# A change to a kernel

A Trainium2 kernel in raw Bass. Each change is traced through the code before it is run; then its result is given, and at the end why.

## The inputs

From the reference program:

~~~python
D_MODEL = 1024
BATCH = 1
SEQ = 256
DEPTH = 1
HEAD_DIM = 64
N_HEADS_MOBA = 8
N_HEADS_SB = 8
D_MOBA = N_HEADS_MOBA * HEAD_DIM
D_SB = N_HEADS_SB * HEAD_DIM
D_MIX = D_MOBA + D_SB
MOBA_BLOCK = 256
MOBA_TOPK = 3
MOBA_Q_CHUNK = 128
SB_Q_BLOCK = 128
REL_BUCKETS = 32
REL_MAX_DIST = 128
PEER_HEADS = 8
PEER_N_KEYS = 128
PEER_N_EXPERTS = PEER_N_KEYS * PEER_N_KEYS
PEER_D_KEY = 256
PEER_TOPK = 16
PEER_TOKEN_CHUNK = 128
PLE_DIM = 256
EPS = 1e-6
kernel_name = "hybrid_moba_stickbreak_peer_layer"
_drawn_inputs = setup_inputs
def setup_inputs(seed: int = 0) -> dict:
    key = jax.random.key(seed)
    ks = jax.random.split(key, 20)
    f = jnp.float32
    nrm = lambda k, shape, s: jax.random.normal(k, shape, f) * s
    gain = lambda k, shape: 1.0 + 0.05 * jax.random.normal(k, shape, f)
    return {
        "x": nrm(ks[0], (BATCH, SEQ, D_MODEL), 1.0),
        "p": nrm(ks[1], (DEPTH, BATCH, SEQ, PLE_DIM), 1.0),
        "rel_bias": nrm(ks[2], (REL_BUCKETS, N_HEADS_MOBA), 0.5),
        "attn_norm": gain(ks[3], (DEPTH, D_MODEL)),
        "w_in": nrm(ks[4], (DEPTH, D_MODEL, 3 * D_MIX), D_MODEL ** -0.5),
        "q_norm": gain(ks[5], (DEPTH, HEAD_DIM)),
        "k_norm": gain(ks[6], (DEPTH, HEAD_DIM)),
        "out_norm_moba": gain(ks[7], (DEPTH, D_MOBA)),
        "out_norm_sb": gain(ks[8], (DEPTH, D_SB)),
        "w_out": nrm(ks[9], (DEPTH, D_MIX, D_MODEL), D_MIX ** -0.5),
        "ffn_norm": gain(ks[10], (DEPTH, D_MODEL)),
        "peer_query": nrm(ks[11], (DEPTH, D_MODEL, PEER_HEADS, PEER_D_KEY), D_MODEL ** -0.5),
        "peer_sub_keys": nrm(ks[12], (DEPTH, 2, PEER_N_KEYS, PEER_D_KEY // 2), (PEER_D_KEY // 2) ** -0.5),
        "peer_u": nrm(ks[13], (DEPTH, PEER_N_EXPERTS, D_MODEL), D_MODEL ** -0.5),
        "peer_v": nrm(ks[14], (DEPTH, PEER_N_EXPERTS, D_MODEL), PEER_HEADS ** -0.5),
        "ple_norm": gain(ks[15], (DEPTH, D_MODEL)),
        "w_ple_gate": nrm(ks[16], (DEPTH, D_MODEL, D_MODEL), D_MODEL ** -0.5),
        "w_ple": nrm(ks[17], (DEPTH, PLE_DIM, D_MODEL), PLE_DIM ** -0.5),
    }
def setup_inputs(seed=0):
    import zlib
    import numpy as np
    out = dict(_drawn_inputs(seed))
    spreads = {}
    factors = {'ple_norm': 8.0}
    for name, (base, spread) in spreads.items():
        noise = np.random.default_rng([zlib.crc32(name.encode()), seed]).standard_normal(out[name].shape)
        drawn = base * np.exp(spread * noise) if base else spread * noise
        out[name] = __import__('jax').numpy.asarray(drawn.astype(out[name].dtype))
    for name, factor in factors.items():
        out[name] = (out[name] * factor).astype(out[name].dtype)
    return out
~~~

## The kernel

This version passes the check below. Parts that the changes do not touch are left out, as marked.

~~~python
from contextlib import ExitStack
import numpy as np
import concourse.bass as bass
from concourse import mybir
P = 128
SEQ = 256
D = 1024
DC = D // P
TT = SEQ // P
HD = 64
NH = 8
REL = 32
N_KEYS = 128
TOPK = 16
PH = 8
PG = 2 * PH
PLE = 256
EPS = 1e-6
SCALE = HD ** -0.5
GW = 512
WARM = 2
FIRST_X = 4 * DC + SEQ
RING = 4
LEAD = 2
FIRST = 40
EXP_AT = 32
PICKS_AT = 36
ONES = 4
EARLY_ONES = 14
BLOCKS = ((0, 1, 16), (1, 3, 8), (4, 4, 4), (8, 8, 1))
PAIRS = sum(n * m for _, n, m in BLOCKS)
assert all(b < m for a0, n, m in BLOCKS for a in range(a0, a0 + n) for b in range(16 // (a + 1)))
SETS = SEQ // 4
PAIR = 2 * RING
N_PAIRS = (N_KEYS - FIRST) // PAIR
assert FIRST + PAIR * N_PAIRS == N_KEYS and 6 * (N_PAIRS - 1) < SETS <= 6 * N_PAIRS
END_PARTS = ((0, 0, 512, 4), (0, 512, 512, 5), (1, 0, 512, 6), (1, 512, 256, 7), (1, 768, 256, 4))
SCORE_BANKS = (4, 5, 6, 7, 0, 1, 2, 3)
TAB = 384
HI_AT, LO_AT = 48, 48
Q_M, K_M, Q_S, K_S, V_M, V_S = range(6)
OUT0, QUERY0, N_GROUPS = 6, 8, 12
def layer_program(nc, x, first, p_t, rel_bias, bucket_onehot, consts, qk_gain, w_in, w_out, w_query,
                  subkeys_t, u_chunks, v_chunks, w_gate, w_ple, out):
    f32, f32r, u32 = mybir.dt.float32, mybir.dt.float32r, mybir.dt.uint32
    ALU, ACT, AX = mybir.AluOpType, mybir.ActivationFunctionType, mybir.AxisListType
    ctx = ExitStack()
    with ctx:
# ... lines 49 to 54 left out
        ZONE = at
        BIG = ZONE + 4 * 13376
        assert BIG + 4 * P * SEQ <= nc.sbuf_usable_end
        def tile(name, shape, offset, dt=f32):
            return nc.alloc_sbuf_tensor_at(name, shape, dt, offset=offset)
        h = tile("h", [P, TT, D], where["h"])
        xt_hi_all = tile("xt_hi", [P, DC * SEQ + 64], where["xt_hi"], f32r)
# ... lines 62 to 73 left out
        UP = BIG + 4 * 24576
# ... lines 75 to 110 left out
        sb_sp = tile("sb_sp", [P, 2, 1536], ZONE + 4 * 5120)
        sb_w = tile("sb_w", [P, 2, 1536], ZONE + 4 * 8192)
        sp_hi = tile("sp_hi", [P, 2, 1536], ZONE + 4 * 8192, f32r)
        sp_lo = tile("sp_lo", [P, 2, 1536], ZONE + 4 * 5120, f32r)
        tri_r = tile("tri_r", [P, 2, P], ZONE + 4 * 4096, f32r)
        qkt_m = tile("qkt_m", [P, 8, SEQ], ZONE + 4 * 11264)
        xs = tile("xs", [P, TT, D], ZONE + 4 * 5120)
        tab_in = tile("tab_in", [REL + 1, TAB + NH], ZONE + 4 * 8192)
        tab_out = tile("tab_out", [NH, TAB], ZONE + 4 * 9216)
        warm = tile("warm", [P, 512], ZONE + 4 * 10240)
        first_raw = tile("first_raw", [P, 4 * DC + DC * (SEQ + GW)], UP)
        first_gain = first_raw[:, 0:4 * DC].rearrange("p (k c) -> p k c", k=4)
        first_pieces = first_raw[:, 4 * DC:].rearrange("p (c n) -> p c n", c=DC)
        xt_raw, first_w = first_pieces[:, :, 0:SEQ], first_pieces[:, :, SEQ:SEQ + GW]
        diag = tile("diag", [P, SEQ], ZONE + 4 * 10752)
        rstd_row = tile("rstd_row", [P, SEQ], ZONE + 4 * 11008)
        t_raw = tile("t_raw", [P, RING, D], ZONE)
        t_lo = tile("t_lo", [P, RING, D], ZONE, f32r)
        hit = tile("hit", [P, PH, TOPK, TOPK], ZONE + 4 * 4096)
        hot_i = tile("hot_i", [P, 2, 4, P], ZONE + 4 * 4096, f32r)
        hot_j = tile("hot_j", [P, 2, 4, 2, P], ZONE + 4 * (5120 + HI_AT), f32r)
        g_hi = tile("g_hi", [P, RING, SEQ], ZONE + 4 * 4096, f32r)
        g_lo = tile("g_lo", [P, RING, SEQ], ZONE + 4 * 5120, f32r)
        t_hi = tile("t_hi", [P, RING, D], ZONE + 4 * 7232, f32r)
        o = ZONE + 4 * 11328
        pick_t = tile("pick_t", [P, 3, SEQ], o); o += 4 * 768
        sk = tile("sk", [P, 2, N_KEYS], o); o += 4 * 256
        pick = tile("pick", [P, TT, 2, P], o); o += 4 * 512
        gate = tile("gate", [P, TT, PH, TOPK], o); o += 4 * 256
        ratio = tile("ratio", [P, SEQ], o); o += 4 * 256
        assert o <= BIG
        low = tile("low", [P, 2, 4, P], ZONE + 4 * 12096)
        gate_hi = tile("gate_hi", [P, SEQ], ZONE + 4 * 12096, f32r)
        gate_lo = tile("gate_lo", [P, SEQ], ZONE + 4 * 12352)
        pairs = [ctx.enter_context(nc.psum_tensor(f"pair{k}", [P, 4, 2, P], f32)) for k in range(2)]
        bank = [pairs[b // 2][:, 2 * (b % 2):2 * (b % 2) + 2, :, :].rearrange("p a b c -> p (a b c)")
                for b in range(4)] + [ctx.enter_context(nc.psum_tensor(f"bank{b}", [P, 512], f32))
                                      for b in range(4, 8)]
        table = nc.dram_tensor("bias_table", (NH, TAB), f32, kind="Internal")
        ple_kept = nc.dram_tensor("ple_kept", (P, TT, D), f32, kind="Internal")
        def xt_half(k, c):
            return half((4, 5, 6, 7)[c // 2] if k == 2 else (0, 1, 4, 5)[c // 2] if k == 1 else c // 2, c % 2)
        def end_t(tt, c):
            return bank[((0, 6, 7, 1), (2, 0, 1, 3))[tt][c // 2]][:, P * (c % 2):P * (c % 2 + 1)]
        def hid_bank(q):
            return bank[(4, 5, 6, 5)[q % RING]][:, 0:SEQ]
        weight_banks = (2, 3, 0, 1, 6, 7)
        def out_bank(g, part, tt):
            return [4, 6, 0, 2][2 * g + part] + tt
        def half(b, j):
            return bank[b][:, 256 * j:256 * (j + 1)]
        lanes = bank[7][:, 0:P]
        top_f = bank[7][:, P:P + PG * TOPK].rearrange("p (g k) -> p g k", g=PG)
        pos_m = bank[1][:, :].rearrange("p (n k) -> p n k", n=4)
        def sem(name):
            return ctx.enter_context(nc.semaphore(name))
        small_loaded, tab_loaded = sem("small_loaded"), sem("tab_loaded")
        x_loaded = [sem(f"x_loaded{tt}") for tt in range(TT)]
        first_x_loaded, gain_kept, qk_squared = sem("first_x_loaded"), sem("gain_kept"), sem("qk_squared")
        piece_loaded = [sem(f"piece_loaded{c}") for c in range(DC)]
        diag_ready, row_made, row_ready = sem("diag_ready"), sem("row_made"), sem("row_ready")
        columns_out, inverse_ready = sem("columns_out"), sem("inverse_ready")
        half_loaded, half_hi, half_lo = [sem("half_loaded0"), sem("half_loaded1")], sem("half_hi"), sem("half_lo")
        tab_made, tab_copied = sem("tab_made"), sem("tab_copied")
        tab_stored, bias_loaded = sem("tab_stored"), sem("bias_loaded")
        warm_ready = sem("warm_ready")
        w_loaded = [sem("w_loaded0"), sem("w_loaded1")]
        w_hi_ready, w_lo_ready, w_used = sem("w_hi_ready"), sem("w_lo_ready"), sem("w_used")
        quarter_loaded = [sem(f"quarter_loaded{b}") for b in range(4)]
        quarter_hi, quarter_lo = sem("quarter_hi"), sem("quarter_lo")
        w8_hi_ready, w8_lo_ready = sem("w8_hi_ready"), sem("w8_lo_ready")
        out_hi_ready, out_lo_ready = [sem("out_hi_ready0"), sem("out_hi_ready1")], [sem("out_lo_ready0"),
                                                                                    sem("out_lo_ready1")]
        out_lo_pool = sem("out_lo_pool")
        columns_half, norm2_ready = sem("columns_half"), sem("norm2_ready")
        v_tile_done, v_out = sem("v_tile_done"), sem("v_out")
        out_done = sem("out_done")
        squares_done, mean_ready, root_ready = sem("squares_done"), sem("mean_ready"), sem("root_ready")
        xs_ready, xt_done, xt_hi_ready, xt_lo_ready = (sem("xs_ready"), sem("xt_done"), sem("xt_hi_ready"),
                                                       sem("xt_lo_ready"))
        group_out = sem("group_out")
        qk_mean, qk_root, qk_normed = sem("qk_mean"), sem("qk_root"), sem("qk_normed")
        qkt_done, qkt_out = sem("qkt_done"), sem("qkt_out")
        z_done, z_softplus, sp_added, sp_masked = sem("z_done"), sem("z_softplus"), sem("sp_added"), sem("sp_masked")
        tri_ready, sp_split_hi, sp_split_lo = sem("tri_ready"), sem("sp_split_hi"), sem("sp_split_lo")
        cum_done, w_exp, w_masked = sem("cum_done"), sem("w_exp"), sem("w_masked")
        qk_done, qk_biased, s_shifted, s_exp = sem("qk_done"), sem("qk_biased"), sem("s_shifted"), sem("s_exp")
        pt_done, pt_out, pv_done, pv_out = sem("pt_done"), sem("pt_out"), sem("pv_done"), sem("pv_out")
        spv_done, spv_out = sem("spv_done"), sem("spv_out")
        h1_ready, query_ready, sk_loaded = sem("h1_ready"), sem("query_ready"), sem("sk_loaded")
        s_done, s_out = sem("s_done"), sem("s_out")
        t_loaded = [sem(f"t_loaded{q}") for q in range(RING)]
        t_hi_ready, t_lo_ready, t_lo_pool = sem("t_hi_ready"), sem("t_lo_ready"), sem("t_lo_pool")
        lanes_ready, ones_ready, late_used = sem("lanes_ready"), sem("ones_ready"), sem("late_used")
        table_row = sem("table_row")
        hid_done, gelu_done = sem("hid_done"), sem("gelu_done")
        hit_used = sem("hit_used")
        gate_shifted, gate_exp, picks_ready = sem("gate_shifted"), sem("gate_exp"), sem("picks_ready")
# ... lines 209 to 223 left out
        def u_lo(q, i):
            return t_lo_pool, RING * i + q + 1
        def used(n):
            if n < OUT0:
                return w_used, n + 1
            return (out_done, 4 * (n - OUT0 + 1)) if n < QUERY0 else (w_used, n + 1 - (QUERY0 - OUT0))
        def split_count(n):
            return n - 2 - 3 * (n > QUERY0)
        def split(n):
            pieces = {0: (quarter_lo, DC), 1: (quarter_lo, DC + 4), 2: (half_lo, 2), QUERY0: (w8_lo_ready, 4),
                      OUT0: (out_lo_ready[0], 1), OUT0 + 1: (out_lo_ready[1], 2)}
            return pieces.get(n, (w_lo_ready, split_count(n)))
        def w_source(n):
            if n < OUT0:
                return w_in[n]
            return w_out[n - OUT0] if n < QUERY0 else w_query[n - QUERY0]
        QSS, QRSTD = stats[:, 8:40], stats[:, 40:72]
        MX0, MX1, SUM = stats[:, 72:80], stats[:, 80:88], stats[:, 88:104]
        GSUM = stats[:, 104:120]
        def norm_stats(k):
            return [stats[:, 120 + 12 * k + 4 * q:124 + 12 * k + 4 * q] for q in range(3)]
        @block.sync
        def _(sp):
            for c in range(DC):
                cols = slice(FIRST_X if c == 0 else 4 * DC + (SEQ + GW) * c, 4 * DC + (SEQ + GW) * (c + 1))
                sp.dma_start(first_raw[:, cols], first[:, cols]).then_inc(piece_loaded[c], 16)
            for b in range(4):
# ... lines 251 to 258 left out
            def load_group(n):
                if n >= 2:
                    sp.wait_ge(*split(n - 2))
                if n - 2 == OUT0:
                    sp.wait_ge(out_lo_pool, 1)
                sp.dma_start(w_raw[:, n % 2, :, :], w_source(n)).then_inc(w_loaded[n % 2], 16)
# ... lines 265 to 288 left out
            def load_chunk(table, q, n):
                sp.dma_start(t_raw[:, q, :], table[bass.ds(n, 1)].rearrange("o p f -> (o p) f")
                             ).then_inc(t_loaded[q], 16)
# ... lines 292 to 298 left out
            def v_loads(first, last, gate_weights):
                with sp.Fori(first, last) as i:
                    if gate_weights:
                        sp.dma_start(wg_raw[:, bass.ds(i - first, 1), :].rearrange("p o n -> p (o n)"),
                                     w_gate[:, bass.ds(i - first, 1), :].rearrange("p o n -> p (o n)")
                                     ).then_inc(wg_loaded, 16)
                    for q in range(RING):
                        sp.wait_ge(v_used, RING * i + q - RING + 1)
                        load_chunk(v_chunks, q, RING * i + q)
# ... lines 308 to 319 left out
        def _(act):
            steps = [0]
            def link(ins):
                steps[0] += 1
                ins.then_inc(act_step, 1)
                act.wait_ge(act_step, steps[0])
            def split_group(n):
                act.wait_ge(w_loaded[n % 2], 16 * ((n - 1) // 2))
                if n >= 2:
                    act.wait_ge(*used(n - 2))
                nc.scalar.activation(w_hi[:, n % 2, :, :], w_raw[:, n % 2, :, :], ACT.Copy).then_inc(w_hi_ready, 1)
            def projection_weights_hi(g):
                act.wait_ge(w_loaded[(OUT0 + g) % 2], 16 * ((OUT0 + g - 1) // 2))
                act.wait_ge(*used(OUT0 + g - 2))
                nc.scalar.activation(w_hi[:, (OUT0 + g) % 2, :, :], w_raw[:, (OUT0 + g) % 2, :, :],
                                     ACT.Copy).then_inc(out_hi_ready[g], 1)
            def squares(k, c, tt, src, dump):
                ss = norm_stats(k)[0]
                nc.scalar.activation(dump, src, ACT.Square, accum_out=ss[:, c:c + 1]).then_inc(squares_done, 1)
            def root(k, first, last):
                _, ms, rstd = norm_stats(k)
                nc.scalar.activation(rstd[:, first:last], ms[:, first:last], ACT.Sqrt).then_inc(root_ready, 1)
            def transposed_hi(k, b, nth):
                act.wait_ge(xt_done, 4 * (k - 1) + nth + 1)
                for c in (2 * b, 2 * b + 1):
                    ins = nc.scalar.activation((xt_hi2 if k == 2 else xt_hi)[:, c, :], xt_half(k, c), ACT.Copy,
                                               scale=gain[:, k, c:c + 1])
                ins.then_inc(xt_hi_ready, 1)
            def out_of_psum(n):
                act.wait_ge(*used(n))
                b = 4 if n == Q_M else 6
                for q in range(2):
                    nc.scalar.activation(qk_nat[:, q, NH * n:NH * (n + 1), :].rearrange("p a b -> p (a b)"),
                                         bank[b + q][:, :], ACT.Copy,
                                         scale=norm_stats(0)[2][:, q:q + 1]).then_inc(group_out, 1)
# ... lines 355 to 377 left out
            def squared(n):
                act.wait_ge(group_out, TT * (n + 1))
                g = slice(NH * n, NH * (n + 1))
                nc.scalar.activation(square[:, :, g, :], qk_nat[:, :, g, :], ACT.Square).then_inc(qk_squared, 1)
            def third_half_hi(k):
                m = slice(256 * k, 256 * (k + 1))
                act.wait_ge(half_loaded[k], 16)
                nc.scalar.activation(w_hi[:, 0, :, m], w_raw[:, 0, :, m], ACT.Copy).then_inc(half_hi, 1)
# ... lines 386 to 431 left out
            def weights_out(b):
                act.wait_ge(pt_done, b + 1)
                if b >= 4:
                    act.wait_ge(pv_done, 1)
                nc.scalar.copy(probs_t[:, b % 4, :], bank[weight_banks[b]][:, :]).then_inc(pt_out, 1)
# ... lines 437 to 482 left out
            def ple_kept_of(u):
                act.wait_ge(ple_done, u + 1)
                tt, q = u // 2, u % 2
                nc.scalar.copy(ple[:, tt, 512 * q:512 * (q + 1)], bank[(0, 2, 1, 3)[u]][:, :]).then_inc(ple_out, 1)
# ... lines 487 to 495 left out
            def query_part(n):
                act.wait_ge(*used(QUERY0 + n))
                for q in range(2):
                    g = 4 * n + 2 * q
                    nc.scalar.copy(query[:, g:g + 2, :].rearrange("p a b -> p (a b)"),
                                   bank[2 * (n % 2) + q][:, :]).then_inc(query_ready, 1)
            def scores_out(n):
                for tt in range(TT):
                    u = TT * n + tt
                    act.wait_ge(s_done, u + 1)
                    nc.scalar.copy(scores[:, tt, 4 * n:4 * n + 4, :].rearrange("p a b -> p (a b)"),
                                   bank[SCORE_BANKS[u]][:, :]).then_inc(s_out, 1)
            query_part(0)
            split_group(10)
# ... lines 510 to 515 left out
            def table_hi(q, count):
                act.wait_ge(t_loaded[q % RING], 16 * count)
                nc.scalar.activation(t_hi[:, q % RING, :], t_raw[:, q % RING, :], ACT.Copy).then_inc(t_hi_ready, 1)
# ... lines 519 to 522 left out
            scores_out(3)
            act.wait_ge(s_out, 8)
            nc.scalar.copy(lanes, iota).then_inc(lanes_ready, 1)
            def u_steps(first, last):
                with act.Fori(first // RING, last // RING) as i:
                    for q in range(RING):
                        table_hi(q + LEAD, i + 1 + (q + LEAD) // RING)
                        act.wait_ge(hid_done, RING * i + q + 1)
                        nc.scalar.activation(slots[:, bass.ds(RING * i + q, 1), :].rearrange("p o t -> p (o t)"),
                                             hid_bank(q), ACT.Gelu).then_inc(gelu_done, 1)
            nc.scalar.preload_act_table(ACT.Gelu)
            def u_gelu(q, i):
                act.wait_ge(hid_done, RING * i + q + 1)
                nc.scalar.activation(slots[:, bass.ds(RING * i + q, 1), :].rearrange("p o t -> p (o t)"),
                                     hid_bank(q), ACT.Gelu).then_inc(gelu_done, 1)
            def ones(nth):
                late = slots[:, bass.ds(ONES * nth + FIRST, ONES), :]
                nc.scalar.activation(late.rearrange("p n (a b) -> p (n a) b", b=P),
                                     iota.unsqueeze(1).to_broadcast([P, 2 * ONES, P]), ACT.Relu, scale=0.0,
                                     bias=1.0).then_inc(ones_ready, 1)
# ... lines 543 to 549 left out
            for q in range(RING):
# ... lines 551 to 557 left out
                u_gelu(q, EXP_AT // RING)
            u_steps(EXP_AT + RING, FIRST)
            def hots_low(s, k):
                for q in range(4):
                    act.wait_ge(hot_hi_ready, 4 * s + q + 1)
                    ins = nc.scalar.activation(hot_j[:, k, q, 1, :], hot_j[:, k, q, 0, :].bitcast(f32), ACT.Copy,
                                               scale=ratio[:, bass.ds(4 * s + q, 1)])
                ins.then_inc(hots_ready, 1)
            def late_step(q, j, last=False):
                n, s = PAIR * j + FIRST + q, 6 * j + 3 * (q // RING) + q % RING
                if not (last and q == PAIR - 1):
                    table_hi(q + LEAD, 2 * j + FIRST // RING + 1 + (q + LEAD) // RING)
                else:
                    act.wait_ge(gated, SETS)
                    gated_hi(0, 0)
                    table_hi(q + LEAD, 2 * j + FIRST // RING + 1 + (q + LEAD) // RING)
                act.wait_ge(hid_done, n + 1)
                nc.scalar.activation(hid_bank(q), hid_bank(q), ACT.Gelu).then_inc(gelu_done, 1)
                if q % RING < 3 and not (last and s >= SETS):
                    k = (3 * (q // RING) + q % RING) % 2
                    act.wait_ge(gates_done, s + 1)
                    nc.scalar.copy(low[:, k, :, :], pairs[k][:, :, 1, :]).then_inc(low_out, 1)
                    if not (last and s + 1 >= SETS):
                        hots_low(s + 1, 1 - k)
            def gated_hi(k, n):
                src = slots[:, bass.ds(n, 1), :].rearrange("p o t -> p (o t)")
                nc.scalar.activation(g_hi[:, k, :], src, ACT.Copy).then_inc(g_hi_ready, 1)
# ... lines 585 to 588 left out
            for q in range(PAIR):
                late_step(q, N_PAIRS - 1, last=True)
            act.wait_ge(late_used, N_KEYS - FIRST)
            def v_step(q, i, skip=(), first=False):
                if q + 1 not in skip:
                    if not (first and q < RING - 1):
                        act.wait_ge(v_used, RING * i + q + 2 - RING)
                    gated_hi((q + 1) % RING, RING * i + q + 1)
                if q + LEAD not in skip:
                    table_hi(q + LEAD, i + 1 + (q + LEAD) // RING + N_KEYS // RING)
            def gate_weights_hi(c):
                act.wait_ge(wg_loaded, 16 * DC)
                at = bass.ds(c, 1)
                nc.scalar.activation(wg_hi[:, at, :], wg_raw[:, at, :], ACT.Copy).then_inc(wg_hi_ready, 1)
            for q in range(RING):
                v_step(q, 0, first=True)
            def v_steps(first, last):
                with act.Fori(first, last) as i:
                    for q in range(RING):
                        v_step(q, i)
# ... lines 609 to 633 left out
        def _(dve):
            steps = [0]
            def link(ins):
                steps[0] += 1
                ins.then_inc(dve_step, 1)
                dve.wait_ge(dve_step, steps[0])
            def split_group(n):
                dve.wait_ge(w_hi_ready, split_count(n))
                nc.vector.tensor_tensor(w_lo[:, n % 2, :, :], w_raw[:, n % 2, :, :],
                                        w_hi[:, n % 2, :, :].bitcast(f32), ALU.subtract).then_inc(w_lo_ready, 1)
            def mean(k, count, first, last, n):
                ss, ms, _ = norm_stats(k)
                dve.wait_ge(squares_done, count)
                nc.vector.tensor_scalar(ms[:, first:last], ss[:, first:last], 1.0 / n, EPS, ALU.mult,
                                        ALU.add).then_inc(mean_ready, 1)
            def inverse(k, count, first, last):
                rstd = norm_stats(k)[2]
                dve.wait_ge(root_ready, count)
                return nc.vector.reciprocal(rstd[:, first:last], rstd[:, first:last])
            def scaled(k, tt):
                nc.vector.tensor_scalar(xs[:, tt, :], h[:, tt, :], norm_stats(k)[2][:, tt:tt + 1], None,
                                        ALU.mult).then_inc(xs_ready, 1)
            def transposed_lo(k, b, nth):
                dve.wait_ge(xt_hi_ready, DC + 4 * (k - 1) + nth + 1)
                for c in (2 * b, 2 * b + 1):
                    nc.vector.scalar_tensor_tensor(out=(xt_lo2 if k == 2 else xt_lo)[:, c, :], in0=xt_half(k, c),
                                                   scalar=gain[:, k, c:c + 1],
                                                   in1=(xt_hi2 if k == 2 else xt_hi)[:, c, :].bitcast(f32),
                                                   op0=ALU.mult, op1=ALU.subtract).then_inc(xt_lo_ready, 1)
# ... lines 663 to 688 left out
            def sum_of_squares(n):
                dve.wait_ge(qk_squared, n + 1)
                g = slice(NH * n, NH * (n + 1))
                return nc.vector.tensor_reduce(QSS.rearrange("p (t g) -> p t g", t=TT)[:, :, g], square[:, :, g, :],
                                               AX.X, ALU.add)
            def third_half_lo(k):
                m = slice(256 * k, 256 * (k + 1))
                dve.wait_ge(half_hi, k + 1)
                nc.vector.tensor_tensor(w_lo[:, 0, :, m], w_raw[:, 0, :, m], w_hi[:, 0, :, m].bitcast(f32),
                                        ALU.subtract).then_inc(half_lo, 1)
# ... lines 699 to 708 left out
            def columns_scaled(g, n, src):
                nc.vector.tensor_tensor(qkt_s[:, g:g + n, :], src.rearrange("p (a t) -> p a t", a=n),
                                        rstd_row[:, :].unsqueeze(1).to_broadcast([P, n, SEQ]),
                                        ALU.mult).then_inc(columns_out, 1)
# ... lines 713 to 724 left out
            def value_out(g, tt):
                if tt:
                    dve.wait_ge(*used(V_M + g))
                else:
                    dve.wait_ge(v_tile_done, g + 1)
                nc.vector.tensor_scalar(v_all[:, tt, 512 * g:512 * (g + 1)], bank[6 + tt][:, :],
                                        norm_stats(0)[2][:, tt:tt + 1], None, ALU.mult).then_inc(v_out, 1)
# ... lines 732 to 744 left out
            def biased(r, dst, first, n, s_from):
                dve.wait_ge(qk_done, r + 1)
                for e in range(2):
                    a, b = first + e, first + e + 2 * n - 1
                    ins = nc.vector.scalar_tensor_tensor(
                        out=dst[:, a:b:2, :], scalar=SCALE,
                        in0=bank[[6, 0, 6][r] + e][:, :].rearrange("p (a b) -> p a b", a=n),
                        in1=skew[:, a:b:2, 0:SEQ - s_from][:, :, ::-1], op0=ALU.mult, op1=ALU.add)
                ins.then_inc(qk_biased, 1)
            def shifted(r, s, mx, n):
                dve.wait_ge(qk_biased, r + 1)
                link(nc.vector.tensor_reduce(mx, s, AX.X, ALU.max))
                for k in range(0, mx.shape[1], 4):
                    nc.vector.tensor_tensor(s[:, k:k + 4, :], s[:, k:k + 4, :],
                                            mx[:, k:k + 4].unsqueeze(2).to_broadcast([P, 4, n]),
                                            ALU.subtract).then_inc(s_shifted, 1)
# ... lines 761 to 770 left out
            def projection_weights_lo(g, part):
                dve.wait_ge(out_hi_ready[g], 1)
                k, c = (OUT0 + g) % 2, slice(4 * part, 4 * part + 4)
                nc.vector.tensor_tensor(w_lo[:, k, c, :], w_raw[:, k, c, :], w_hi[:, k, c, :].bitcast(f32),
                                        ALU.subtract).then_inc(out_lo_ready[g], 1)
            def attended(tt):
                dve.wait_ge(pv_done, tt + 1)
                r = SUM[:, 8 * tt:8 * tt + 8].unsqueeze(2).to_broadcast([P, NH, HD])
                nc.vector.tensor_tensor(o_nat[:, tt, 0:512].rearrange("p (a b) -> p a b", a=NH),
                                        bank[2 + tt][:, :].rearrange("p (a b) -> p a b", a=NH), r,
                                        ALU.mult).then_inc(pv_out, 1)
# ... lines 782 to 793 left out
            def projected(g, tt, part):
                if g:
                    dve.wait_ge(out_done, 6 + 2 * tt - part)
                cols = slice(512 * g, 512 * g + 512)
                ins = nc.vector.scalar_tensor_tensor(out=h[:, tt, cols], in0=bank[out_bank(g, part, tt)][:, :],
                                                     scalar=r_out[:, 2 * part + tt:2 * part + tt + 1],
                                                     in1=h[:, tt, cols], op0=ALU.mult, op1=ALU.add)
                if part:
                    link(ins)
                else:
                    ins.then_inc(h1_ready, 1)
            def ninth_lo(q):
                dve.wait_ge(w8_hi_ready, q // 2 + 1)
                c = slice(2 * q, 2 * q + 2)
                nc.vector.tensor_tensor(w_lo[:, 0, c, :], w_raw[:, 0, c, :], w_hi[:, 0, c, :].bitcast(f32),
                                        ALU.subtract).then_inc(w8_lo_ready, 1)
# ... lines 810 to 829 left out
            def table_lo(q, count):
                dve.wait_ge(t_hi_ready, count)
                nc.vector.tensor_tensor(t_lo[:, q % RING, :], t_raw[:, q % RING, :],
                                        t_hi[:, q % RING, :].bitcast(f32), ALU.subtract).then_inc(t_lo_ready, 1)
            def top16(jobs):
                def each(op):
                    done = []
                    for job in jobs:
                        steps[0] += 1
                        op(*job).then_inc(dve_step, 1)
                        done.append(steps[0])
                    return done
                def after(done, op):
                    waits = iter(done)
                    def waited(*job):
                        dve.wait_ge(dve_step, next(waits))
                        return op(*job)
                    return each(waited)
                first = each(lambda src, v, i, rest: nc.vector.max(v[:, 0:8], src))
                replaced = after(first, lambda src, v, i, rest: nc.vector.match_replace(rest, v[:, 0:8], src, -3e38))
# ... lines 850 to 853 left out
            def halves(tt, g):
                top16([(scores[:, tt, g + k, :], top_v[:, tt, g + k, :], top_i[:, tt, g + k, :], rest[:, k, 0:P])
                       for k in range(2)])
            def pairs_of(tt):
                v = top_v[:, tt, :, :].rearrange("p (h two) k -> p h two k", two=2)
                link(nc.vector.tensor_copy(top_f, top_i[:, tt, :, :]))
                place = 0
                for a, n, m in BLOCKS:
                    ins = nc.vector.tensor_tensor(
                        cand[:, :, place:place + n * m].rearrange("p h (a b) -> p h a b", a=n),
                        v[:, :, 0, a:a + n].unsqueeze(3).to_broadcast([P, PH, n, m]),
                        v[:, :, 1, 0:m].unsqueeze(2).to_broadcast([P, PH, n, m]), ALU.add)
                    place += n * m
                link(ins)
            def best_of(tt, h):
                top16([(cand[:, hh, :], best_v[:, tt, hh, :], pos_u[:, 0, TOPK * hh:TOPK * (hh + 1)],
                        rest[:, hh % 2, 0:PAIRS]) for hh in (h, h + 1)])
# ... lines 871 to 890 left out
            def picked(tt, q):
# ... lines 892 to 896 left out
                def summed():
                    ins = nc.vector.tensor_reduce(pick[:, tt, q, :].rearrange("p (a b) -> p a b", a=PH),
                                                  hit[:, :, :, :], AX.X, ALU.add)
                    ins.then_inc(hit_used, 1)
                    dve.wait_ge(hit_used, 2 * tt + q + 1)
                return [lambda: link(nc.vector.tensor_tensor(hit[:, :, :, :], number_of, place, ALU.is_equal)),
                        lambda: link(nc.vector.tensor_tensor(hit[:, :, :, :], hit[:, :, :, :], number, ALU.mult)),
                        summed]
            def gates_of_picks():
                dve.wait_ge(gate_exp, 1)
                link(nc.vector.tensor_reduce(GSUM.rearrange("p (a b) -> p a b", a=TT), gate[:, :, :, :], AX.X,
                                             ALU.add))
                link(nc.vector.reciprocal(GSUM, GSUM))
                nc.vector.tensor_tensor(gate[:, :, :, :], gate[:, :, :, :],
                                        GSUM.rearrange("p (a b) -> p a b", a=TT).unsqueeze(3).to_broadcast(
                                            [P, TT, PH, TOPK]), ALU.mult).then_inc(picks_ready, 1)
            for n in range(4):
                for tt in range(TT):
                    dve.wait_ge(s_out, TT * n + tt + 1)
                    for g in (4 * n, 4 * n + 2):
                        halves(tt, g)
            dve.wait_ge(lanes_ready, 1)
            for tt in range(TT):
# ... lines 920 to 923 left out
                for q in range(2):
                    for step in picked(tt, q):
                        step()
            for n in range(FIRST + ONES * EARLY_ONES, N_KEYS, 8):
                ins = nc.vector.memset(slots[:, n:n + 8, :], 1.0)
            link(ins)
# ... lines 930 to 939 left out
            def one_hots(k, s):
                chosen = pick_t[:, 0, bass.ds(4 * s, 4)].unsqueeze(2).to_broadcast([P, 4, P])
                nc.vector.tensor_tensor(hot_i[:, k, :, :], lanes.unsqueeze(1).to_broadcast([P, 4, P]), chosen,
                                        ALU.is_equal)
                for q in range(4):
                    t = 4 * s + q
                    nc.vector.tensor_scalar(hot_j[:, k, q, 0, :], lanes, pick_t[:, 1, bass.ds(t, 1)],
                                            pick_t[:, 2, bass.ds(t, 1)], ALU.is_equal,
                                            ALU.mult).then_inc(hot_hi_ready, 1)
            def gated_set(k, s):
                dve.wait_ge(low_out, s + 1)
                nc.vector.tensor_tensor(pairs[k][:, :, 0, :], pairs[k][:, :, 0, :], low[:, k, :, :],
                                        ALU.add).then_inc(summed, 1)
                dve.wait_ge(summed, s + 1)
                dst = slots[:, :, bass.ds(4 * s, 4)]
                nc.vector.tensor_tensor(dst, dst, pairs[k][:, :, 0, :].rearrange("p t j -> p j t"),
                                        ALU.mult).then_inc(gated, 1)
            def late_gelu(q, n):
                dve.wait_ge(gelu_done, n + 1)
                dst = slots[:, bass.ds(n, 1), :].rearrange("p o t -> p (o t)")
                nc.vector.tensor_tensor(dst, dst, hid_bank(q), ALU.mult).then_inc(late_used, 1)
            def late_step(q, j, first=False, last=False):
                m, s = PAIR * j + q, 6 * j + 3 * (q // RING) + q % RING
                k = (3 * (q // RING) + q % RING) % 2
                has = q % RING < 3 and not (last and s >= SETS)
                if not (first and q == 0):
                    dve.wait_ge(gated, min(s, SETS) if last else s)
                late_gelu(q, m + FIRST)
                if has:
                    dve.wait_ge(late_used, m + 1)
                    gated_set(k, s)
                if has and not (last and s + 2 >= SETS):
                    dve.wait_ge(gates_done, s + 1)
                    one_hots(k, s + 2)
            for k in range(2):
                one_hots(k, k)
            dve.wait_ge(gelu_done, FIRST)
            dve.wait_ge(ones_ready, EARLY_ONES)
            for q in range(PAIR):
# ... lines 979 to 984 left out
            def gated_lo(k, n):
                dve.wait_ge(g_hi_ready, n + 1)
                src = slots[:, bass.ds(n, 1), :].rearrange("p o t -> p (o t)")
                nc.vector.tensor_tensor(g_lo[:, k, :], src, g_hi[:, k, :].bitcast(f32),
                                        ALU.subtract).then_inc(g_lo_ready, 1)
            gated_lo(0, 0)
            late_step(PAIR - 1, N_PAIRS - 1, last=True)
            def v_step(q, i, skip=()):
                if q + 1 not in skip:
                    gated_lo((q + 1) % RING, RING * i + q + 1)
                if q + LEAD not in skip:
                    table_lo(q + LEAD, N_KEYS + RING * i + q + LEAD + 1)
            def gate_weights_lo(c):
                dve.wait_ge(wg_hi_ready, c + 1)
                at = bass.ds(c, 1)
                nc.vector.tensor_tensor(wg_lo[:, at, :], wg_raw[:, at, :], wg_hi[:, at, :].bitcast(f32),
                                        ALU.subtract).then_inc(wg_lo_ready, 1)
# ... lines 1002 to 1010 left out
            for tt in range(TT):
                if tt:
                    dve.wait_ge(v_used, N_KEYS)
                else:
                    dve.wait_ge(v_tile0_done, 1)
                for q in range(2):
# ... lines 1017 to 1037 left out
        def _(pool):
            def strict(t, e, half_s):
                if half_s == 0:
                    v = t[:, e, 0:1024].rearrange("p (i t) -> p i t", i=4)[:, :, 0:P]
                else:
                    v = t[:, e, 1024:1536].rearrange("p (i t) -> p i t", i=4)
                return nc.gpsimd.affine_select(out=v, in_=v, compare_op=ALU.is_gt, fill=0.0, base=0,
                                               pattern=[[0, 4], [1, P]], channel_multiplier=-1)
            for e in range(2):
# ... lines 1047 to 1066 left out
            def table_lo(q, n):
                pool.wait_ge(t_hi_ready, n + 1)
                nc.gpsimd.tensor_tensor(t_lo[:, q, :], t_raw[:, q, :], t_hi[:, q, :].bitcast(f32),
                                        ALU.subtract).then_inc(t_lo_pool, 1)
# ... lines 1071 to 1076 left out
        def _(pe):
            mm = nc.tensor.matmul
            def transpose(src, tt, c, dst):
                return nc.tensor.transpose(dst, src[:, tt, P * c:P * (c + 1)], ident)
            def transposes(k, count):
                for tt in range(TT):
                    pe.wait_ge(xs_ready, count + tt + 1)
                    for c in range(DC):
                        ins = transpose(xs, tt, c, xt_half(k, c)[:, P * tt:P * (tt + 1)])
                        if tt and c % 2:
                            ins.then_inc(xt_done, 1)
            def three(dst, pairs, last=None):
                n = len(pairs)
                for c, ((ah, al), (bh, bl)) in enumerate(pairs):
                    mm(dst, ah, bh, start=(c == 0), stop=False)
                    mm(dst, ah, bl, start=False, stop=False)
                    ins = mm(dst, al, bh, start=False, stop=(c == n - 1))
                return ins
            def rows_group(n, b, tile_done=None, read=None):
                if n != K_M:
                    pe.wait_ge(*split(n))
                for tt in range(TT):
# ... lines 1099 to 1101 left out
                    for c in range(DC):
                        if n == K_M and tt == 0 and c % 2 == 0:
                            pe.wait_ge(quarter_lo, DC + c // 2 + 1)
                        mm(bank[b + tt][:, :], xt_hi[:, c, t], w_hi[:, n % 2, c, :], start=(c == 0), stop=False)
                        mm(bank[b + tt][:, :], xt_hi[:, c, t], w_lo[:, n % 2, c, :], start=False, stop=False)
                        ins = mm(bank[b + tt][:, :], xt_lo[:, c, t], w_hi[:, n % 2, c, :], start=False,
                                 stop=(c == DC - 1))
                    if tile_done and tt == 0:
                        ins.then_inc(tile_done, 1)
                ins.then_inc(w_used, 1)
            def columns_group(n, b):
                x_hi, x_lo = (xt_hi2, xt_lo2) if n >= QUERY0 else (xt_hi, xt_lo)
                for q in range(4):
                    if n == Q_S and q % 2 == 0:
                        pe.wait_ge(half_lo, q // 2 + 1)
                    elif q == 0:
# ... lines 1118 to 1120 left out
                    for c in range(DC):
                        if n == QUERY0 and q == 0:
                            pe.wait_ge(xt_lo_ready, 2 * DC + c + 1)
                        mm(dst, w_hi[:, n % 2, c, m], x_hi[:, c, :], start=(c == 0), stop=False)
                        mm(dst, w_lo[:, n % 2, c, m], x_hi[:, c, :], start=False, stop=False)
                        ins = mm(dst, w_hi[:, n % 2, c, m], x_lo[:, c, :], start=False, stop=(c == DC - 1))
                    if n == K_S and q == 1:
                        ins.then_inc(columns_half, 1)
                ins.then_inc(w_used, 1)
# ... lines 1130 to 1184 left out
            def softmax_scores(r, tt, first, n, b):
                width = P * (tt + 1)
                for i in range(n):
                    for e in range(2):
                        hh = first + 2 * i + e
                        rows = slice(HD * e, HD * (e + 1))
                        ins = mm(bank[b + e][:, width * i:width * (i + 1)], qkt_m[rows, hh // 2, P * tt:P * (tt + 1)],
                                 qkt_m[rows, 4 + hh // 2, 0:width], start=True, stop=True)
                ins.then_inc(qk_done, 1)
# ... lines 1194 to 1249 left out
            def out_transposes(part, out_ready):
                pe.wait_ge(out_ready, 2)
                for c in range(4 * part, 4 * part + 4):
                    for tt in range(TT):
                        ins = transpose(o_nat, tt, c, xt_half(1, c)[:, P * tt:P * (tt + 1)])
                    if c % 2:
                        ins.then_inc(xt_done, 1)
# ... lines 1257 to 1267 left out
            def projection(g, part, tt):
                if g:
                    pe.wait_ge(out_lo_ready[1], 2 - part)
                else:
                    pe.wait_ge(out_lo_pool if part else out_lo_ready[0], 1)
                t, k = slice(P * tt, P * (tt + 1)), (OUT0 + g) % 2
                dst = bank[out_bank(g, part, tt)][:, :]
                for nth in range(4):
                    c = 4 * part + nth
                    pe.wait_ge(xt_lo_ready, DC + (1 if part else 5) + nth)
                    mm(dst, xt_hi[:, c, t], w_hi[:, k, c, :], start=(nth == 0), stop=False)
                    mm(dst, xt_hi[:, c, t], w_lo[:, k, c, :], start=False, stop=False)
# ... lines 1280 to 1286 left out
            for tt in range(TT):
                for part in (1, 0):
                    projection(1, part, tt)
            def embedding(u):
                tt, q = u // 2, u % 2
                t, d = slice(P * tt, P * (tt + 1)), slice(512 * q, 512 * (q + 1))
                three(bank[(0, 2, 1, 3)[u]][:, :],
                      [((pt_hi[:, c, t], pt_lo[:, c, t]), (wp_hi[:, c, d], wp_lo[:, c, d]))
                       for c in range(PLE // P)]).then_inc(ple_done, 1)
            pe.wait_ge(ple_lo, 5)
            for tt in range(TT):
                pe.wait_ge(xs_ready, tt + 1)
                for c in range(DC):
                    ins = transpose(xs, tt, c, xt_half(2, c)[:, P * tt:P * (tt + 1)])
                    if tt and c % 2:
                        ins.then_inc(xt_done, 1)
                pe.wait_ge(h1_ready, 3 + tt)
                for q in range(2):
                    embedding(2 * tt + q)
            def key_scores(n):
                if n == 0:
                    pe.wait_ge(sk_loaded, 16)
                pe.wait_ge(query_ready, 2 * (n + 1))
                for tt in range(TT):
                    t = slice(P * tt, P * (tt + 1))
                    for q in range(4):
                        g = 4 * n + q
                        ins = mm(bank[SCORE_BANKS[TT * n + tt]][:, P * q:P * (q + 1)], query[:, g, t],
                                 sk[:, g % 2, :], start=True, stop=True)
                    ins.then_inc(s_done, 1)
            for n in range(4):
                if n < 2:
                    pe.wait_ge(ple_out, 2 * n + 2)
                else:
                    pe.wait_ge(query_ready, 2 * (n - 1))
                columns_group(QUERY0 + n, 2 * (n % 2))
                if n:
                    key_scores(n - 1)
            key_scores(3)
            def hidden(q):
                three(hid_bank(q), [((t_hi[:, q, P * c:P * (c + 1)], t_lo[:, q, P * c:P * (c + 1)]),
                                               (xt_hi2[:, c, :], xt_lo2[:, c, :])) for c in range(DC)]
                      ).then_inc(hid_done, 1)
            for q in range(RING):
                pe.wait_ge(*u_lo(q, 0))
                if q == RING - 1:
                    pe.wait_ge(gelu_done, q - 1)
                else:
                    pe.wait_ge(s_out, q + 1)
                hidden(q)
            def bank_before(q):
                return 2 if q % 2 else RING
            def u_steps(first, last):
                with pe.Fori(first // RING, last // RING) as i:
                    for q in range(RING):
                        pe.wait_ge(*u_lo(q, i))
                        pe.wait_ge(gelu_done, RING * i + q - bank_before(q) + 1)
                        hidden(q)
            u_steps(RING, PICKS_AT)
            pe.wait_ge(hit_used, 2 * TT)
            for q in range(2):
                for tt in range(TT):
                    ins = nc.tensor.transpose(bank[q][:, P * tt:P * (tt + 1)], pick[:, tt, q, :], ident)
                ins.then_inc(pick_t_done, 1)
            pe.wait_ge(picks_ready, 1)
            for tt in range(TT):
                ins = nc.tensor.transpose(bank[2][:, P * tt:P * (tt + 1)],
                                          gate[:, tt, :, :].rearrange("p a b -> p (a b)"), ident)
            ins.then_inc(pick_t_done, 1)
            u_steps(PICKS_AT, FIRST)
            def gates(k, s):
                pe.wait_ge(hots_ready, s + 1)
                for q in range(4):
                    ins = mm(pairs[k][:, q, :, :].rearrange("p a b -> p (a b)"), hot_i[:, k, q, :],
                             hot_j[:, k, q, :, :].rearrange("p a b -> p (a b)"), start=True, stop=True)
                ins.then_inc(gates_done, 1)
            def late_step(q, j, first=False, last=False):
                m, s = PAIR * j + q, 6 * j + 3 * (q // RING) + q % RING
                k = (3 * (q // RING) + q % RING) % 2
                pe.wait_ge(*u_lo(q, 2 * j + FIRST // RING))
                if first and q < bank_before(q):
                    pe.wait_ge(gelu_done, m + FIRST - bank_before(q) + 1)
                else:
                    pe.wait_ge(late_used, m - bank_before(q) + 1)
                hidden(q % RING)
                if q % RING < 3 and not (last and s >= SETS):
                    if not (first and s < 2):
                        pe.wait_ge(gated, s - 1)
                    gates(k, s)
            for q in range(PAIR):
                late_step(q, 0, first=True)
            with pe.Fori(1, N_PAIRS - 1) as j:
                for q in range(PAIR):
                    late_step(q, j)
            for q in range(PAIR):
                late_step(q, N_PAIRS - 1, last=True)
            def expert_sum(q, i, first=False, tiles=(0, 1)):
                if 0 in tiles:
                    if first and q < LEAD:
                        pe.wait_ge(*u_lo(q, N_KEYS // RING))
                    else:
                        pe.wait_ge(t_lo_ready, RING * i + q - LEAD + 1)
                    pe.wait_ge(g_lo_ready, RING * i + q + 1)
                for tt in tiles:
                    t = slice(P * tt, P * (tt + 1))
                    for w in range(2):
                        d = slice(512 * w, 512 * (w + 1))
                        dst = bank[2 * tt + w][:, :]
                        mm(dst, g_hi[:, q, t], t_hi[:, q, d], start=first and q == 0, stop=False,
                           skip_group_check=True)
                        mm(dst, g_hi[:, q, t], t_lo[:, q, d], start=False, stop=False, skip_group_check=True)
                        ins = mm(dst, g_lo[:, q, t], t_hi[:, q, d], start=False, stop=True,
                                 skip_group_check=True)
                if 1 in tiles:
                    ins.then_inc(v_used, 1)
                return ins
            def end_transposes(tt):
                for c in range(DC):
                    if c % 4 == 0:
                        pe.wait_ge(h2_ready, 2 * tt + c // 4 + 1)
                    ins = transpose(h, tt, c, end_t(tt, c))
                    if c % 2:
                        ins.then_inc(end_t_done, 1)
            pe.wait_ge(gated, SETS)
            for q in range(RING):
                expert_sum(q, 0, first=True)
            with pe.Fori(1, N_KEYS // RING - 1) as i:
                for q in range(RING):
                    expert_sum(q, i)
# ... lines 1416 to 1440 left out
def bucket_table():
    dist = np.arange(TAB) - (P - 1)
    n = np.maximum(dist, 0)
    exact = REL // 2
    large = exact + (np.log(np.maximum(n, 1) / exact) / np.log(128 / exact) * (REL - exact)).astype(np.int64)
    bucket = np.where(n < exact, n, np.minimum(large, REL - 1))
    bucket = np.where(dist < 0, REL, bucket)
    return (np.arange(REL + 1)[:, None] == bucket[None, :]).astype(np.float32)
def constants():
    i = np.arange(P)
    tri = np.where(i[:, None] >= i[None, :], -1.0 / SCALE, 0.0)
    return np.ascontiguousarray(np.stack(
        [np.eye(P), tri, np.full((P, P), -1.0 / SCALE), np.broadcast_to(i, (P, P))], axis=1).astype(np.float32))
def by_group(w, width=GW):
    k, n = w.shape
    return np.ascontiguousarray(w.reshape(k // P, P, n // width, width).transpose(2, 1, 0, 3))
def kernel(**inputs):
    import concourse.bacc as bacc
# ... lines 1459 to 1465 left out
    arrays = {
# ... lines 1467 to 1473 left out
        "qk_gain": np.stack([np.tile(a["q_norm"][0], 2), np.tile(a["k_norm"][0], 2)], axis=1),
# ... lines 1475 to 1485 left out
    args = [nc.dram_tensor(k, v.shape, mybir.dt.from_np(v.dtype), kind="ExternalInput").ap() for k, v in arrays.items()]
    out = nc.dram_tensor("out", (SEQ, D), mybir.dt.float32, kind="ExternalOutput").ap()
    layer_program(nc, *args, out)
    r = run_bass_kernel_spmd(nc, [arrays], core_ids=[0])
    return r.results[0]["out"].reshape(1, SEQ, D)
~~~

## The check

Each version is built for the chip and then run in the instruction-level simulator with its race detector on. The run must end, and the outputs must be finite and agree with the reference within bounds. A version can fail by a data race, a semaphore race, a deadlock, NaN or inf, wrong values, a read of memory that it has not written, or a refusal by the build. The simulator fills memory that was never written with NaN and refuses most reads of bytes that still belong to an earlier tile.

## Change 1, to the kernel above

~~~diff
--- before.py
+++ after.py
@@ -153,7 +153,7 @@
         def end_t(tt, c):
             return bank[((0, 6, 7, 1), (2, 0, 1, 3))[tt][c // 2]][:, P * (c % 2):P * (c % 2 + 1)]
         def hid_bank(q):
-            return bank[(4, 5, 6, 5)[q % RING]][:, 0:SEQ]
+            return bank[(4, 5, 4, 6)[q % RING]][:, 0:SEQ]
         weight_banks = (2, 3, 0, 1, 6, 7)
         def out_bank(g, part, tt):
             return [4, 6, 0, 2][2 * g + part] + tt
@@ -1329,13 +1329,13 @@
                       ).then_inc(hid_done, 1)
             for q in range(RING):
                 pe.wait_ge(*u_lo(q, 0))
-                if q == RING - 1:
-                    pe.wait_ge(gelu_done, q - 1)
+                if q == 2:
+                    pe.wait_ge(gelu_done, 1)
                 else:
-                    pe.wait_ge(s_out, q + 1)
+                    pe.wait_ge(s_out, min(q + 1, 3))
                 hidden(q)
             def bank_before(q):
-                return 2 if q % 2 else RING
+                return RING if q % 2 else 2
             def u_steps(first, last):
                 with pe.Fori(first // RING, last // RING) as i:
                     for q in range(RING):
~~~

### Trace

1. Hunks.
   - `hid_bank`: banks by q%4 go from (4,5,6,5) to (4,5,4,6). PE, ACT and DVE all use it.
   - First PE loop: q=2 now waits `gelu_done` 1. The others wait `s_out` min(q+1,3), so q=3 waits 3.
   - `bank_before`: even q now gives 2, odd q gives 4. It feeds the `gelu_done` and `late_used` waits in `u_steps` and `late_step`.

2. Does each bank recur at the distance `bank_before` states? The bank sequence is 4,5,4,6,4,5,4,6. Bank 4 recurs every 2 steps, at even q. Bank 5 (q=1) and bank 6 (q=3) recur every 4. The function matches, including q=4..7, because RING is even.

3. First trips against the score banks (4,5,6,7,0,1,2,3).
   - Step 0 writes bank 4 after `s_out` 1, the copy of score unit 0.
   - Step 1 writes bank 5 after `s_out` 2.
   - Step 2 rewrites bank 4 after `gelu_done` 1, the Gelu of step 0.
   - Step 3 writes bank 6 after `s_out` 3, the copy of unit 2, which was bank 6. `min` gives exactly that count.

   Every first write follows the ACT read of that bank.

4. Can step 2 deadlock? ACT's step 0 does `table_hi(2)`, waits `hid_done` 1 and then runs Gelu. None of these needs PE step 2. Step 3 needs `t_hi` slot 3, made in ACT step 1 after Gelu 0, and needs only `hid_done` values that already come.

5. `u_steps` waits `gelu_done >= 4i+q-bank_before+1`.
   - i=1: q=0 waits 3 (step 2, bank 4); q=1 waits 2 (step 1, bank 5); q=2 waits 5 (step 4, bank 4); q=3 waits 4 (step 3, bank 6).
   - i=9: step 36 waits 35, step 37 waits 34, step 38 waits 37, step 39 waits 36.

   Each count is the Gelu of the bank's last user.

6. Could the pick section now cycle? Part of ACT's loop at EXP_AT is left out. To reach `pick_t_done`, PE passes steps 32..35, which now need at most `gelu_done` 33 (step 34). The old distances needed 34 (step 35). The demand before the transposes has therefore shrunk. Step 36's larger demand, 35, comes after all three `pick_t_done` increments, so an ACT wait on them is not held by it.

7. Late steps, first trip (m=q).
   - q=0: 0<2, so `gelu_done` 39: step 38, bank 4.
   - q=1: 1<4, so `gelu_done` 38: step 37, bank 5.
   - q=2: 2<2 is false, so `late_used` 1: DVE has read bank 4 of m=0.
   - q=3: `gelu_done` 40: step 39, bank 6.
   - q=4 waits `late_used` 3 (m=2), q=5 waits 2 (m=1), q=6 waits 5 (m=4), q=7 waits 4 (m=3).

   Middle, j=5: m=40 waits 39 and m=41 waits 38. Last, m=86 waits 85 and m=87 waits 84. In every case the DVE multiply of the previous occupant is complete.

8. Does the shorter distance at even late steps cycle with the gates? PE step m waits for DVE `late_gelu` of m-2. That needs ACT's Gelu of m-2 and the gated sets before it. Those sets need `gates` issued by PE no later than m-3, plus ACT's `low`. `hots_low(s+1)` takes hots made in DVE's step for s-1, whose `gates_done` is past. Nothing in the chain needs PE step m. For q=0 the occupant is the previous q=2, before the gate-less q=3, and the chain is the same.

9. Bank conflicts. Adjacent steps use different banks, 6 to 4 at the wrap included. So PE filling step m does not touch ACT's bank for m-1. In the late phase DVE reads a bank after `gelu_done`; ACT's next Gelu is on another bank, and its return to this one follows `hid_done`, hence `late_used`. The gates stay in banks 0-3 and `lanes` in bank 7. The Trainium skill's PSUM page guards by bank × quadrant, and these waits cover whole banks.

10. Did removing a wait uncover something else? Odd late steps wait on older `late_used` values. The gate pairs keep their own `gated` wait, and the table operands keep `u_lo`. `hid_done` still follows each step's matmuls in order, so its meaning for table reuse is unchanged.

11. Tail: bank 6 is now last read by DVE at m=87, and `end_t` uses bank 6. ACT waits `late_used` 88 before `gated_hi` 1, DVE waits that for `g_lo`, and PE waits `g_lo_ready` 2 in `expert_sum(1)`. Expert sums use banks 0-3, and the printed end transposes also wait `h2_ready`. The last ACT step needs `gated` 64, reached at q=4 (s=63) independently of q=7. The closing calls in the left-out tail are not visible, but PE has already passed that chain.

12. Operands keep their shape [128,256] fp32 at the start of a bank, and `start=(c == 0)` in `three` resets each group. The riskiest access is the rewrite of bank 4 two steps later at late q=2, first trip. `pe.wait_ge(late_used, m - bank_before(q) + 1)` closes it with value 1. No fault was found, so the forecast is a pass.

Verdict before the run: it passes the check (chance of passing: 95 in 100).

### Result

The version passed the check. It also gave the right result on a Trainium2 chip.

## Why change 1 passed

A near version failed with a data race:

~~~text
PsumBankConflict: PSUM bank conflict (core 0): PE WRITE(bank5) and the earlier Activation READ(bank5) both use PSUM bank 5, partitions 0-31, and nothing orders them: the earlier instruction is Activation instruction #145 and engine PE is only synchronized with Activation instructions through #144.
Prior Instruction I-668 : ACT Activation wait:S[hid_done]>=2 out=[dt.float32@slots_65_set+256:[[32768, 128], [1, 256]]] in=[dt.float32@bank5_set:[[512, 128], [1, 256]], 0, 1, 0] func=ActivationFunctionType.Gelu  update:S[gelu_done]++1
[cut]
~~~

From that version to this one:

~~~diff
--- before.py
+++ after.py
@@ -154,5 +154,5 @@
             return bank[((0, 6, 7, 1), (2, 0, 1, 3))[tt][c // 2]][:, P * (c % 2):P * (c % 2 + 1)]
         def hid_bank(q):
-            return bank[(4, 5, 6, 5)[q % RING]][:, SEQ * (q % RING == 3):SEQ * (1 + (q % RING == 3))]
+            return bank[(4, 5, 4, 6)[q % RING]][:, 0:SEQ]
         weight_banks = (2, 3, 0, 1, 6, 7)
         def out_bank(g, part, tt):
@@ -1330,12 +1330,16 @@
             for q in range(RING):
                 pe.wait_ge(*u_lo(q, 0))
-                if q < RING - 1:
-                    pe.wait_ge(s_out, q + 1)
+                if q == 2:
+                    pe.wait_ge(gelu_done, 1)
+                else:
+                    pe.wait_ge(s_out, min(q + 1, 3))
                 hidden(q)
+            def bank_before(q):
+                return RING if q % 2 else 2
             def u_steps(first, last):
                 with pe.Fori(first // RING, last // RING) as i:
                     for q in range(RING):
                         pe.wait_ge(*u_lo(q, i))
-                        pe.wait_ge(gelu_done, RING * (i - 1) + q + 1)
+                        pe.wait_ge(gelu_done, RING * i + q - bank_before(q) + 1)
                         hidden(q)
             u_steps(RING, PICKS_AT)
@@ -1361,8 +1365,8 @@
                 k = (3 * (q // RING) + q % RING) % 2
                 pe.wait_ge(*u_lo(q, 2 * j + FIRST // RING))
-                if first and q < RING:
-                    pe.wait_ge(gelu_done, m + FIRST - RING + 1)
+                if first and q < bank_before(q):
+                    pe.wait_ge(gelu_done, m + FIRST - bank_before(q) + 1)
                 else:
-                    pe.wait_ge(late_used, m - RING + 1)
+                    pe.wait_ge(late_used, m - bank_before(q) + 1)
                 hidden(q % RING)
                 if q % RING < 3 and not (last and s >= SETS):
~~~

The place most easily broken is the first reuse of a PSUM bank, at PE step 2. `(4, 5, 4, 6)[q % RING]` puts steps 0 and 2 both in bank 4. Without its own wait, step 2 would have only `u_lo(2, 0)`. In `table_hi(q + LEAD, ...)` order, that split is made before step 0's Gelu, so it proves nothing about the Gelu's read. `pe.wait_ge(gelu_done, 1)` closes this. Step 3 takes bank 6 behind `s_out` 3, so it no longer meets step 1. Later, `bank_before` waits for the bank's last reader at distance 2 or 4.

The near version put steps 1 and 3 in the two halves of bank 5, and step 3 waited only on `u_lo`. Its message names the `hid_done` >= 2 Gelu, #145, which is step 1's. PE was synchronized only through #144, likely the table split issued just before it. The other access is likely step 3's matmul.

The rule comes from the message and from the Trainium skill's PSUM page: engines must be ordered per bank × quadrant. Disjoint columns of one bank still collide.

The trace in hindsight. The forecast was right. Steps 2, 3, 5 and 7 decided it: they match each bank to its last user and count the waits. Recounted, 3, 2, 5, 4 at i=1, 35, 34, 37, 36 at i=9, and `late_used` 85 and 84 for m=86 and 87 all hold. Step 4 rests partly on ACT's opening calls, which are left out. Step 6 rests partly on left-out lines of the EXP_AT loop, and step 11 on the left-out tail. The pass settles the deadlock doubts of steps 4, 6 and 8 for this build. Step 12 called the late q=2 rewrite the riskiest access, while the near version's message points to the opening loop, covered in steps 3 and 4.

To carry over. When the map from step to PSUM bank changes, recompute for every step, the opening steps included, the distance to that bank's last reader, and check that a wait covers that reader. Disjoint columns in one bank do not remove the need, and an operand-ready wait may be met before that read is issued.
